# A change to a kernel

A Trainium2 kernel in raw Bass. Each change is traced through the code before it is run; then its result is given, and at the end why.

## The inputs

From the reference program:

~~~python
D_MODEL = 1024
BATCH = 1
SEQ = 256
DEPTH = 2
GRID_W = 64
D_MIX = D_MODEL
GROUP_W = D_MIX // 4
HEAD_DIM = 64
CONV_A_WIDTH = 31
GQA_HEADS = GROUP_W // HEAD_DIM
GQA_KV_HEADS = 2
CHUNK = 128
SGU_GROUPS = GROUP_W // HEAD_DIM
SGU_GROUP_DIM = GROUP_W // SGU_GROUPS
MLA_HEADS = GROUP_W // HEAD_DIM
MLA_Q_LORA = 3 * D_MODEL // 16
MLA_KV_LORA = D_MODEL // 8
MLA_NOPE = 64
MLA_ROPE = 32
MLA_V = GROUP_W // MLA_HEADS
Q_BLOCK = 128
ROPE_THETA = 10000.0
D_FF = 2816
FFN_CONV_WIDTH = 3
DEEPNORM_ALPHA = (2 * DEPTH) ** 0.25
DEEPNORM_BETA = (8 * DEPTH) ** -0.25
LN_EPS = 1e-5
RMS_EPS = 1e-6
SPLIT_SIZES = (2 * GROUP_W,
               GQA_HEADS * HEAD_DIM,
               GQA_KV_HEADS * HEAD_DIM,
               GQA_KV_HEADS * HEAD_DIM,
               2 * GROUP_W,
               MLA_Q_LORA,
               MLA_KV_LORA,
               MLA_ROPE)
D_IN_PROJ = sum(SPLIT_SIZES)
FFN_RESIDUAL = 0.5
SSD_HEADS = 16
SSD_HEAD_DIM = 64
SSD_GROUPS = 2
BLOCK = 128
def setup_inputs(seed=0):
    out = dict(first_inputs(seed))
    for name, value in second_inputs(seed + 1).items():
        if name != "x":
            out[name + "_2"] = value
    return out
def setup_inputs(seed=0):
    import zlib
    import numpy as np
    out = dict(_drawn_inputs(seed))
    spreads = {}
    factors = {'conv_a_b': 6.826,
     'ln_a_g': 8.0,
     'ln_a_b': 8.0,
     'qk_norm_q': 8.0,
     'qk_norm_k': 8.0,
     'sgu_ln_g': 8.0,
     'sgu_ln_b': 8.0,
     'sgu_b': 8.0,
     'mla_q_norm': 8.0,
     'mla_kv_norm': 8.0,
     'ffn_conv_b': 5.047,
     'mem_norm_2': 7.318,
     'mem_knorm_2': 8.0,
     'ssd_conv_b_2': 3.876,
     'attn_bqkv_2': 4.558,
     'attn_qnorm_2': 7.924,
     'attn_knorm_2': 8.0,
     'attn_sinks_2': 117.503,
     'attn_bo_2': 4.145,
     'xattn_norm_2': 8.0,
     'xattn_qnorm_2': 8.0}
    for name, (base, spread) in spreads.items():
        noise = np.random.default_rng([zlib.crc32(name.encode()), seed]).standard_normal(out[name].shape)
        drawn = base * np.exp(spread * noise) if base else spread * noise
        out[name] = __import__('jax').numpy.asarray(drawn.astype(out[name].dtype))
    for name, factor in factors.items():
        out[name] = (out[name] * factor).astype(out[name].dtype)
    return out
~~~

## The kernel

This version passes the check below. Parts that the changes do not touch are left out, as marked.

~~~python
from contextlib import ExitStack
import numpy as np
import concourse.bass as bass
from concourse import mybir
ALU = mybir.AluOpType
ACT = mybir.ActivationFunctionType
F32 = mybir.dt.float32
F32R = mybir.dt.float32r
AX_X = mybir.AxisListType.X
P = 128
T = 256
TT = T // P
D = 1024
KT = D // P
HALF = 512
# ... lines 16 to 18 left out
UNIT = 2048
RING = 3
# ... lines 21 to 34 left out
PICK_ROWS = 80
# ... lines 36 to 47 left out
def constants():
    cols, total = constant_columns()
# ... lines 50 to 56 left out
        half = h // 2
# ... lines 58 to 108 left out
    pick = np.zeros((PICK_ROWS, 16, P))
# ... lines 110 to 145 left out
def weight_units():
# ... lines 147 to 160 left out
    place, landed, q = {}, [0] * RING, 0
# ... lines 162 to 164 left out
        place[name] = (n, n % RING, landed[n % RING], None if raw else q)
# ... lines 166 to 170 left out
    def next(self, sem, k=1):
        key = id(sem)
        self.value[key] = self.value.get(key, 0) + k
        if self.turn is None:
            return self.value[key]
        assert key in self.per, "a semaphore that the loop doesn't declare"
        return self.turn * self.per[key] + self.value[key]
# ... lines 178 to 189 left out
    def claim(self, bank, name):
        self.fills[bank] += 1
        assert name not in self.of, name
        self.of[name] = (bank, self.fills[bank])
        return self.fills[bank]
def attention_heads(kind, buf, l=0):
    heads = []
    if kind == "gqa":
        for h in range(4):
            r, kv = 64 * (h % 2), h // 2
            q, k, v = buf["q"], buf["k"], buf["v"]
            heads.append(dict(
# ... lines 202 to 205 left out
                scale=0.125, h=h))
    elif kind == "mla":
        for h in range(4):
            q, k, v = buf["q"], buf["k"], buf["v"]
            r = 64 * (h % 2)
            heads.append(dict(
# ... lines 212 to 215 left out
                scale=96.0 ** -0.5, h=h))
# ... lines 217 to 228 left out
def mixed_block_kernel(nc, inp, consts, mem_dram, out, upto=None):
    cols, ncols = constant_columns()
    ngroups, prow = parameter_rows()
    place = weight_units()
    names = Names()
    mem_turned = nc.dram_tensor("mem_turned", (TT, P, KT, P), F32, kind="Internal").ap()
    with ExitStack() as ctx:
        def sb(name, shape, dt=F32):
            return ctx.enter_context(nc.sbuf_tensor(name, shape, dt))
        def sem(name):
            return ctx.enter_context(nc.semaphore(name))
        bank = [ctx.enter_context(nc.psum_tensor(f"bank{b}", [P, HALF], F32)) for b in range(8)]
        raw = sb("raw", [P, RING, UNIT])
        w_hi = sb("w_hi", [P, RING, UNIT], F32R)
        w_lo = sb("w_lo", [P, RING, UNIT], F32R)
        x = sb("x", [P, TT, D])
        xt_both = sb("xt_both", [P, KT, 2, T], F32R)
        xt_hi, xt_lo = xt_both[:, :, 0, :], xt_both[:, :, 1, :]
# ... lines 247 to 253 left out
        con = sb("con", [P, cols["pick"][0]])
        par = sb("par", [P, ngroups, P])
        wide = sb("wide", [P, 2, D])
        st = sb("st", [P, 64])
        eps = sb("eps", [P, 4])
        bn = sb("bn", [P, TT, 2, 6])
        mv = sb("mv", [P, TT, 2])
# ... lines 261 to 387 left out
        memx = carve("start", TT, D)
        ident = con[:, cols["ident"][0]:cols["ident"][0] + P]
        def cst(name):
            a, w = cols[name]
            return con[:, a:a + w]
        def par_col(name, i=0):
            g, at, _ = prow[name]
            return par[:, g, at + i:at + i + 1]
        landed = [sem(f"landed{s}") for s in range(RING)]
        hi_ready = sem("hi_ready")
        unit_split = sem("unit_split")
        act_split = sem("act_split")
        xhi_ready = sem("xhi_ready")
# ... lines 401 to 403 left out
        mem_in = sem("mem_in")
        unit_passed = sem("unit_passed")
        bank_full = [sem(f"bank_full{b}") for b in range(8)]
        bank_drained = [sem(f"bank_drained{b}") for b in range(8)]
        ident_in = sem("ident_in")
        const_in = sem("const_in")
        early_in = sem("early_in")
        stage_in = sem("stage_in")
# ... lines 412 to 418 stand in the diff
        small_in = sem("small_in")
        z_ready = sem("z_ready")
        sd_ready = sem("sd_ready")
        var_ready = sem("var_ready")
        center_ready = sem("center_ready")
        silu_ready = sem("silu_ready")
        gate_scaled = sem("gate_scaled")
        half_copied = sem("half_copied")
# ... lines 427 to 465 left out
        xlo_ready = sem("xlo_ready")
# ... lines 467 to 486 left out
        def turned_at(k):
            return 2 * (k // 4) + k % 2, k % 4 // 2
# ... lines 489 to 554 left out
        def _(pe):
            seen = Count()
            mm = pe.matmul
            def claim(b, name):
                n = names.claim(b, name)
                if n >= 2:
                    pe.wait_ge(bank_drained[b], n - 1)
                return bank[b]
# ... lines 563 to 565 left out
            def weights(name, shape):
                q = place[name][3]
                pe.wait_ge(unit_split, q + 1)
# ... lines 569 to 575 left out
            class First:
                def __init__(self):
                    self.due = True
                def __call__(self, ins):
                    if self.due:
                        ins.then_inc(unit_passed, 1)
                    self.due = False
                    return ins
            xt = (xt_hi, xt_lo)
            stream_due = []
            high_due = []
            def high_tile(k):
# ... lines 588 to 590 left out
            def stream_tile(k):
                while stream_due and stream_due[0][0] <= k:
                    name = stream_due.pop(0)[1]
                    if name is None:
                        pe.wait_ge(xlo_ready, seen.next(xlo_ready))
# ... lines 596 to 604 left out
            def token_major(dst, w, tt, c0, n, first, start=True):
                for k in range(KT):
                    stream_tile(k)
# ... lines 608 to 611 left out
            def both_tiles(dst, w, first):
                if not stream_due:
# ... lines 614 to 616 left out
                for k in range(KT):
                    high_tile(k)
                    for j in range(2):
                        for s in range(2):
                            first(mm(dst[:, T * j:T * j + T], w[s][:, k, P * j:P * j + P], xt_hi[:, k, :],
                                     start=k == 0 and j == 0 and s == 0, stop=False, skip_group_check=True))
                for k in range(KT):
                    stream_tile(k)
                    for j in range(2):
                        ins = mm(dst[:, T * j:T * j + T], w[0][:, k, P * j:P * j + P], xt_lo[:, k, :], start=False,
                                 stop=k == KT - 1, skip_group_check=True)
                return ins
            def pair_fm(unit, b, name):
# ... lines 630 to 635 stand in the diff
                first = First()
                for tt in range(TT):
                    ins = token_major(dst[:, 256 * tt:256 * tt + 256], w, tt, 0, 256, first)
                ins.then_inc(bank_full[b], 1)
            def turn(src, tag):
                for b in range(4):
                    claim(b, f"{tag}.t{b}")
# ... lines 643 to 646 left out
            def turn_half(tag, src, tt, h):
                for k in range(4 * h, 4 * h + 4):
                    b, half = turned_at(k)
                    b = names.of[f"{tag}.t{b}"][0]
                    ins = pe.transpose(bank[b][:, T * half + P * tt:T * half + P * tt + P],
                                       src[:, tt, P * k:P * k + P], ident)
                    if tt == TT - 1 and half:
# ... lines 654 to 663 left out
            def value_tiles(part):
                for k in part:
                    ins = mm(bank[4][:, 0:256], m_x[:, k, :], v_w[:, k, :], start=k == 0, stop=k == KT - 1,
                             skip_group_check=True)
# ... lines 668 to 714 left out
            def turned(tag, biased=False):
                assert not stream_due and not high_due
                for k in range(KT):
                    b, half = turned_at(k)
# ... lines 719 to 731 left out
            def out_unit(units, u, halves=None):
# ... lines 733 to 740 left out
                def rows_of(tt, h, parts=(0, 1)):
                    b = 4 + 2 * tt + h
                    for r in parts:
                        for p, (s, v) in enumerate(PASSES):
                            ins = first(mm(bank[b][:, :], act[s][:, u % 2, r, P * tt:P * tt + P],
                                           w[v][:, r, HALF * h:HALF * h + HALF],
# ... lines 747 to 763 left out
            def start():
                pe.wait_ge(ident_in, 16)
                pe.wait_ge(ready, 1)
                def turn_parameters(b, first, groups):
                    claim(b, f"par{first}")
                    for i, g in enumerate(groups):
                        ins = pe.transpose(bank[b][:, P * i:P * i + P], stage[:, g, :], ident)
                    ins.then_inc(bank_full[b], 1)
                pe.wait_ge(early_in, 16 * EARLY_DMAS)
# ... lines 773 to 779 stand in the diff
                mean_squares("mem", x_sq, 1)
                pair_tm("mem4", 2, "memv4")
                mean_squares("mem", x_sq, 2)
                mean_squares("mem", x_sq, 3)
                w = weights("mem5", (KT, 256))
                token_major(claim(3, "memv5")[:, 0:256], w, 0, 0, 256, First()).then_inc(bank_full[3], 1)
                pe.wait_ge(stage_in, 16 * STAGE_DMAS)
                turn_parameters(6, 1, range(1, 5))
# ... lines 788 to 799 left out
            def ffn_any(tag, prev, scaled):
# ... lines 801 to 803 left out
                q0 = place[f"{tag}.gate0"][3]
                def split_unit(k, turns, a):
                    pe.wait_ge(unit_split, q0 + k + 1 if turns is None else turns * 6 + q0 + k + 1)
                    return [w[:, (q0 + k) % RING, :].rearrange("p (a b) -> p a b", a=a) for w in (w_hi, w_lo)]
                def up_pair(k, b, turns):
                    w = split_unit(k, turns, KT)
                    both_tiles(bank[b], w, First()).then_inc(bank_full[b], 1)
# ... lines 811 to 1416 left out
        def _(act):
            seen = Count()
            def step(ins):
                ins.then_inc(act_step, 1)
                act.wait_ge(act_step, seen.next(act_step))
            def full(name):
                b, n = names.of[name]
                act.wait_ge(bank_full[b], n)
                return bank[b]
# ... lines 1426 to 1428 left out
            def drained(name, ins):
                ins.then_inc(bank_drained[names.of[name][0]], 1)
# ... lines 1431 to 1433 left out
            def split():
                q = split_next[0]
                split_next[0] += 1
                slot, value, begun, n = split_waits(q)
                act.wait_ge(landed[slot], value)
                if begun is not None:
                    act.wait_ge(unit_passed, begun)
                copy(w_hi[:, q % RING, 0:n], raw[:, slot, 0:n]).then_inc(hi_ready, 1)
            def split_in_loop(tag, k, turn):
                q = place[f"{tag}.gate0"][3] + k
# ... lines 1444 to 1446 left out
                copy(w_hi[:, q % RING, :], raw[:, slot, :]).then_inc(hi_ready, 1)
            def take_stream(tag, gain, bias=None):
                for k in range(KT):
                    b, half = turned_at(k)
                    src = full(f"{tag}.t{b}")[:, T * half:T * half + T]
                    if half and bias is None:
                        act.wait_ge(xlo_ready, seen.next(xlo_ready))
                    if bias is None:
                        act.activation(xt_hi[:, k, :], src, ACT.Identity, scale=gain(k),
                                       bias=0.0).then_inc(xhi_ready, 1)
                        continue
                    ins = act.activation(xt_raw[:, k, :], src, ACT.Identity, scale=gain(k), bias=bias(k))
                    if half:
                        drained(f"{tag}.t{b}", ins)
                    elif k % 2:
                        ins.then_inc(xhi_ready, 1)
                if bias is not None:
                    seen.next(xlo_ready, 4)
            def out_rows(units):
                for _ in range(units):
                    split()
# ... lines 1468 to 1478 stand in the diff
                    drained(f"par{first}", copy(par[:, first:first + n, :], b[:, 0:P * n]))
# ... lines 1480 to 1487 stand in the diff
                    taken(f"memk{j}")
                    squares(mem_k, j)
                split()
                split()
                key(0)
                split()
                key(1)
                split()
                key(2)
                for tt in range(TT):
                    act.wait_ge(var_ready, seen.next(var_ready))
                    act.activation(sd[:, tt:tt + 1], mv[:, tt, 1:2], ACT.Sqrt, bias=eps[:, 0:1]).then_inc(sd_ready, 1)
                deviation("mem", 0)
                deviation("mem", 1)
# ... lines 1502 to 1506 left out
                deviation("mem", 2)
                deviation("mem", 3)
# ... lines 1509 to 1512 left out
                take_stream("x0", lambda k: par_col("ln_in_g", k), lambda k: par_col("ln_in_b", k))
            def squares(raw, h):
                act.activation(x_sq[:, 2 * h:2 * h + 2, :], raw[:, 2 * h:2 * h + 2, :],
                               ACT.Square).then_inc(sq_ready, 1)
            def deviation(tag, h):
                b = full(f"{tag}.ms{h}")
                drained(f"{tag}.ms{h}", act.activation(x_sd[:, h, :], b[:, 0:T], ACT.Sqrt, bias=eps[:, 1:2]))
# ... lines 1520 to 1524 left out
            def norm(tag, l):
                if tag in ("mix", "ffn"):
                    for tt in range(TT):
                        act.wait_ge(var_ready, seen.next(var_ready))
                        act.activation(sd[:, tt:tt + 1], mv[:, tt, 1:2], ACT.Sqrt,
                                       bias=eps[:, 0:1]).then_inc(sd_ready, 1)
# ... lines 1531 to 1544 left out
                def deviations(t0, t1):
                    act.activation(sd[:, t0:t1], st[:, t0:t1], ACT.Sqrt, scale=1.0 / D,
                                   bias=eps[:, 1:2]).then_inc(sd_ready, 1)
# ... lines 1548 to 1594 left out
            def convffn(l):
                tag = f"conv{l}"
                cw, cb = prow[f"ffn_conv_w{l}a"][0], prow[f"ffn_conv_w{l}b"][0]
                def center(c, src, dst, tile0, turn):
                    for j in range(2):
                        t = tile0 + 2 * c + j
                        at = bass.ds(44 + t, 1) if turn is None else bass.ds(turn * 4 + 44 + t, 1)
                        ins = act.activation(dst[:, c % 2, j, :], src[:, j, :], ACT.Identity,
                                             scale=par[:, cw, at], bias=par[:, cb, at])
# ... lines 1604 to 1637 left out
            def attention(heads, tag, behind={}):
# ... lines 1639 to 1647 left out
                for h, d in enumerate(heads):
                    act.wait_ge(max_ready, seen.next(max_ready))
                    b = full(f"{tag}.s{h}")
                    for t in range(TT):
                        at, n = d["at"][t], d["keys"][t]
                        scale = qscale[:, h, t:t + 1] if d["scale"] is None else d["scale"]
                        ins = act.activation(prob[:, h % 2, at:at + n], b[:, at:at + n], ACT.Exp,
                                             scale=scale, bias=nmax[:, h % 2, t:t + 1],
                                             accum_out=expsum[:, h % 2, t:t + 1])
# ... lines 1657 to 1671 left out
            def mixer(l):
# ... lines 1673 to 1694 left out
                drained(f"{t}.qss", act.activation(g_dev.rearrange("p a b -> p (a b)"), k[:, 0:8], ACT.Sqrt, scale=64.0,
                                                   bias=eps[:, 2:3]))
# ... lines 1697 to 1706 left out
                def exponentials(p, parts=(0, 1)):
                    if 0 in parts:
                        act.wait_ge(max_ready, seen.next(max_ready))
                    for i in parts:
                        b = full(f"{t}.s{p}{i}")
                        for tt in range(TT):
                            scale = g_qs[:, 2 * p + i, tt:tt + 1] if p < 2 else m_qs[:, tt:tt + 1]
                            ins = act.activation(pair_prob[p % 2][:, i, T * tt:T * tt + T], b[:, T * tt:T * tt + T],
                                                 ACT.Exp, scale=scale, bias=p_nmax[:, p % 2, i, tt:tt + 1],
                                                 accum_out=p_expsum[:, p % 2, i, tt:tt + 1])
# ... lines 1717 to 1733 left out
                def activate_a():
                    act.wait_ge(anorm_ready, seen.next(anorm_ready))
                    for j in range(2):
                        ins = act.activation(mix[:, j, :], a_acc[:, j, :], ACT.Silu,
                                             scale=par_col("ln_a_g", 2 * l + j), bias=par_col("ln_a_b", 2 * l + j))
# ... lines 1739 to 1777 left out
            def ssd():
# ... lines 1779 to 1796 left out
                def squares(g):
                    for tt in range(TT):
# ... lines 1799 to 1803 left out
                        act.activation(st[:, 16 + i:17 + i], st[:, 8 + i:9 + i], ACT.Sqrt,
                                       scale=1.0 / HALF, bias=eps[:, 1:2]).then_inc(sd_ready, 1)
                split()
                for j in range(6):
                    split()
                    b = full(f"sx{j}")
                    for e in range(2):
                        k = 2 * j + e
                        ins = act.activation(s_x[:, k, :], b[:, T * e:T * e + T], ACT.Identity,
                                             scale=par_col("ssd_conv_w_2", 36 + k), bias=par_col("ssd_conv_b_2", k))
# ... lines 1814 to 1862 left out
                for k in range(4):
                    b = full(f"spo{k}")
                    for j in range(2):
                        ins = act.activation(mix[:, 8 + 2 * k + j, :], b[:, T * j:T * j + T], ACT.Copy,
                                             scale=par_col("pool_scale_2", 2 * k + j))
# ... lines 1868 to 1872 left out
                for b in (0, 2):
                    full(f"sy.t{b}")
                    for j in range(2):
                        k = 4 * (b // 2) + 2 * j
                        ins = act.activation(mix[:, k, :], bank[b][:, T * j:T * j + T], ACT.Identity,
                                             scale=par_col("ssd_norm_2", k))
# ... lines 1879 to 1883 left out
            def swa():
                def keys():
                    b = full("w4")
                    for i in range(2):
                        ins = act.activation(w_q[:, 8 + i, :], b[:, T * i:T * i + T], ACT.Identity,
                                             bias=par_col("attn_bqkv_2", 8 + i))
# ... lines 1890 to 1895 left out
                def queries(j):
                    b = full(f"w{j}")
                    for i in range(2):
                        k = 2 * j + i
                        ins = act.activation(w_sq[:, 2 + 2 * (j % 2) + i, :], b[:, T * i:T * i + T], ACT.Square,
                                             bias=par_col("attn_bqkv_2", k))
                    ins.then_inc(sq_ready, 1)
                    for i in range(2):
                        k = 2 * j + i
                        ins = act.activation(w_q[:, k, :], b[:, T * i:T * i + T], ACT.Identity,
                                             scale=par_col("attn_qnorm_2"), bias=w_gained[:, k:k + 1])
                    drained(f"w{j}", ins)
                def deviations(j):
                    b = full(f"wss{j}")
                    part = w_sd[:, 2 * j:2 * j + (2 if j < 2 else 4), :, :].rearrange("p a b c -> p (a b c)")
                    drained(f"wss{j}", act.activation(part, b[:, 0:8 if j < 2 else 16], ACT.Sqrt, scale=64.0,
                                                      bias=eps[:, 2:3]))
                def exponentials(p, parts=(0, 1)):
                    if 0 in parts:
                        act.wait_ge(max_ready, seen.next(max_ready))
                    for e in parts:
                        for tt, n, at in ((0, P, 0), (1, T, P)):
                            part = w_prob[:, 2 * (p % 4) + e, at:at + n]
                            act.activation(part, part, ACT.Exp, scale=w_qs[:, p, e, tt:tt + 1],
                                           bias=w_nmax[:, p % 2, e, tt:tt + 1],
                                           accum_out=w_expsum[:, p % 2, e, tt:tt + 1])
                    if 1 not in parts:
                        return
                    for e in range(2):
                        ins = act.activation(w_sinkexp[:, p % 2, e, :], w_nmax[:, p % 2, e, :], ACT.Exp,
                                             bias=w_sink[:, 0, 2 * p + e:2 * p + e + 1])
# ... lines 1927 to 1931 left out
                def result(p):
                    act.wait_ge(even_rows, seen.next(even_rows))
                    b = full(f"w.o{p}")
                    if p >= 4 and p % 2 == 0:
                        act.wait_ge(unit_passed, place[f"swaout{p // 2 - 2}"][0] + 2)
# ... lines 1937 to 1976 left out
            def xattn(l):
                split()
                for j in range(4):
# ... lines 1980 to 1982 left out
                    act.activation(x_sq[:, 2 * j:2 * j + 2, :], b[:, :], ACT.Square).then_inc(query_squared, 1)
                    for c in range(2):
                        ins = act.activation(x_q[:, 2 * j + c, :], b[:, T * c:T * c + T], ACT.Copy,
                                             scale=par_col("xattn_qnorm_2", 2 * l + c))
                    drained(f"xq{l}.{j}", ins)
                act.wait_ge(qsum_ready, seen.next(qsum_ready))
                act.activation(qscale[:, :, :], qscale[:, :, :], ACT.Sqrt).then_inc(sd_ready, 1)
# ... lines 1990 to 1995 left out
        def _(dve):
            seen = Count()
            def step(ins):
                ins.then_inc(vec_step, 1)
                dve.wait_ge(vec_step, seen.next(vec_step))
            def full(name):
                b, n = names.of[name]
                dve.wait_ge(bank_full[b], n)
                return bank[b]
# ... lines 2005 to 2007 left out
            def drained(name, ins):
                ins.then_inc(bank_drained[names.of[name][0]], 1)
            def stt(out, in0, scalar, in1, op0, op1):
                return dve.scalar_tensor_tensor(out=out, in0=in0, scalar=scalar, in1=in1, op0=op0, op1=op1)
# ... lines 2012 to 2021 left out
            def split():
                q = split_next[0]
                split_next[0] += 1
                slot, _, _, n = split_waits(q)
                dve.wait_ge(hi_ready, q + 1)
                tt_(w_lo[:, q % RING, 0:n], raw[:, slot, 0:n], w_hi[:, q % RING, 0:n].bitcast(F32),
                    ALU.subtract).then_inc(unit_split, 1)
            def split_half(i):
                q = split_next[0]
                slot, n = split_waits(q)[0], UNIT // 2
                dve.wait_ge(hi_ready, q + 1)
                part = slice(n * i, n * i + n)
                ins = tt_(w_lo[:, q % RING, part], raw[:, slot, part], w_hi[:, q % RING, part].bitcast(F32), ALU.subtract)
                if i:
                    ins.then_inc(unit_split, 1)
                    split_next[0] += 1
            def split_in_loop(tag, k, turn):
                q = place[f"{tag}.gate0"][3] + k
                slot = split_waits(q)[0]
                dve.wait_ge(hi_ready, turn * 6 + q + 1)
                tt_(w_lo[:, q % RING, :], raw[:, slot, :], w_hi[:, q % RING, :].bitcast(F32),
                    ALU.subtract).then_inc(unit_split, 1)
            def split_operand(side, src):
                step(dve.tensor_copy(act_hi[:, side, :, :], src))
                tt_(act_lo[:, side, :, :], src, act_hi[:, side, :, :].bitcast(F32),
                    ALU.subtract).then_inc(act_split, 1)
            def out_rows(units, written, order=range(8)):
                def pair(u):
                    written[u]()
                    if u >= 2:
                        dve.wait_ge(unit_passed, place[units[u - 2]][0] + 2)
# ... lines 2053 to 2060 left out
            def take_stream(tag, gain, biased=False):
                if biased:
                    rounded_at = seen.next(xround_ready, 4) - 4
                    def high(pair):
                        part, b = slice(2 * pair, 2 * pair + 2), 2 * (pair // 2)
                        if pair % 2 == 0:
                            dve.wait_ge(xhi_ready, seen.next(xhi_ready))
                        else:
                            taken(f"{tag}.t{b}")
                            taken(f"{tag}.t{b + 1}")
                        dve.tensor_copy(xt_hi[:, part, :], xt_raw[:, part, :]).then_inc(xround_ready, 1)
                    def low(pair):
                        part = slice(2 * pair, 2 * pair + 2)
                        dve.wait_ge(xround_ready, rounded_at + pair + 1)
                        tt_(xt_lo[:, part, :], xt_raw[:, part, :], xt_hi[:, part, :].bitcast(F32),
                            ALU.subtract).then_inc(xlo_ready, 1)
                    high(0)
                    low(0)
                    high(1)
                    low(1)
                    high(2)
                    high(3)
                    low(2)
                    low(3)
                    return
                for k in range(KT):
                    b, half = turned_at(k)
                    dve.wait_ge(xhi_ready, seen.next(xhi_ready))
                    src = full(f"{tag}.t{b}")
                    ins = stt(xt_lo[:, k, :], src[:, T * half:T * half + T], gain(k),
                              xt_hi[:, k, :].bitcast(F32), ALU.mult, ALU.subtract)
                    if half:
                        drained(f"{tag}.t{b}", ins)
                    else:
                        ins.then_inc(xlo_ready, 1)
# ... lines 2096 to 2099 left out
            def stats_half(tt, h, src):
                dve.bn_stats(bn[:, tt, h, :], src[:, HALF * h:HALF * h + HALF]).then_inc(vec_step, 1)
                seen.next(vec_step)
            def aggregate(tt):
                dve.wait_ge(vec_step, seen.next(vec_step, 0))
                dve.bn_aggr(mv[:, tt, :], bn[:, tt, :, :]).then_inc(var_ready, 1)
# ... lines 2106 to 2109 left out
            def center_scale(tt, dst, src):
                inverse(tt)
                return dve.tensor_scalar(dst, src, mv[:, tt, 0:1], rs[:, tt:tt + 1], ALU.subtract, ALU.mult)
            def head_norm(tag, h, raw, dst, gain, done):
                taken(f"{tag}.ms{h}")
                step(dve.reciprocal(x_sd[:, h, :], x_sd[:, h, :]))
                for c in range(2):
                    k = 2 * h + c
                    ins = stt(dst[:, k, :], raw[:, k, :], gain(c), x_sd[:, h, :], ALU.mult, ALU.mult)
                ins.then_inc(done, 1)
            def start():
                dve.memset(stage[:, :, :], 0.0).then_inc(stage_clear, 1)
                dve.memset(eps[:, 0:1], LN_EPS)
                dve.memset(eps[:, 1:2], RMS_EPS)
                dve.memset(eps[:, 2:3], 64 * RMS_EPS)
                dve.memset(eps[:, 3:4], 96 * RMS_EPS)
# ... lines 2126 to 2138 stand in the diff
                    if j == 2:
                        for tt in range(TT):
                            dve.wait_ge(x_in, 16 * TT)
                            stats(tt, x[:, tt, :])
                    if j == 3:
                        for tt in range(TT):
                            center_scale(tt, z[:, tt, :], x[:, tt, :]).then_inc(z_ready, 1)
# ... lines 2146 to 2149 left out
                take_stream("x0", None, biased=True)
# ... lines 2151 to 2154 left out
                def cols(name, l):
                    g, at, _ = prow[name]
                    return par[:, g, at + KT * l:at + KT * l + KT]
                tt_(both_g[:, :], cols("ln_ffn_g", 1), cols("ffn1_norm_2", 0), ALU.mult)
                step(tt_(both_b[:, :], cols("ln_ffn_b", 1), cols("ffn1_norm_2", 0), ALU.mult))
            def memory_key(h):
                head_norm("mem", h, mem_k, mem_k, lambda c: par_col("mem_knorm_2", c), mem_ready)
            def residual(tag, l, tt, h):
                name, factor = RESIDUAL[tag, l]
                b = full(f"{name}.{tt}{h}")
                part = x[:, tt, HALF * h:HALF * h + HALF]
# ... lines 2166 to 2182 left out
            def layer_norm(tag, l):
# ... lines 2184 to 2187 left out
                def normed(tt, c0, n):
                    dve.tensor_scalar(z[:, tt, c0:c0 + n], x[:, tt, c0:c0 + n], mv[:, tt, 0:1], rs[:, tt:tt + 1],
                                      ALU.subtract, ALU.mult).then_inc(z_ready, 1)
# ... lines 2191 to 2210 left out
                if (tag, l) == ("ffn", 1):
                    dve.wait_ge(wide_in, 32 * 5)
                    dve.wait_ge(z_ready, seen.next(z_ready, 3))
                    for tt in range(TT):
                        step(tt_(x[:, tt, :], z[:, tt, :], wide[:, 0, :], ALU.mult))
                        tt_(x[:, tt, :], x[:, tt, :], wide[:, 1, :], ALU.add).then_inc(wide_used, 1)
# ... lines 2217 to 2250 left out
            def ffn(kind, l):
# ... lines 2252 to 2261 left out
                def add_halves(dst, what, c, turn):
                    for j in range(2):
# ... lines 2264 to 2266 left out
                        tt_(dst[:, c % 2, j, :], bank[b][:, 0:T], f_low[:, "gu".index(what), j, :],
                            ALU.add).then_inc(bank_drained[b], 1)
# ... lines 2269 to 2299 left out
            def convffn(l):
# ... lines 2301 to 2315 left out
                def sums(c, turn):
                    for j in range(2):
                        b, n = names.of[f"{tag}.g{c}.{j}"]
                        dve.wait_ge(half_copied, seen.next(half_copied))
                        tt_(f_sum[:, j, :], bank[b][:, 0:T], f_low[:, 0, j, :], ALU.add).then_inc(bank_drained[b], 1)
# ... lines 2321 to 2358 left out
                    dve.tensor_scalar(nmax[:, h % 2, :], rmax[:, h % 2, :], -d["scale"], None,
                                      ALU.mult).then_inc(max_ready, 1)
# ... lines 2361 to 2834 left out
        def _(pool):
            seen = Count()
            def step(ins):
                ins.then_inc(pool_step, 1)
                pool.wait_ge(pool_step, seen.next(pool_step))
            def full(name):
                b, n = names.of[name]
                pool.wait_ge(bank_full[b], n)
# ... lines 2843 to 2846 left out
            def apply_wide(next_load, z_count, behind):
                pool.wait_ge(wide_in, seen.next(wide_in, 0))
                pool.wait_ge(z_ready, seen.next(z_ready, z_count))
                pool.wait_ge(unit_split, place[behind][3] + 1)
# ... lines 2851 to 2878 left out
            def start():
# ... lines 2880 to 2882 left out
                pool.wait_ge(xlo_ready, 4)
# ... lines 2884 to 2886 left out
                pool.tensor_tensor(out=m_turned, in0=xt_hi[:, :, :].bitcast(F32), in1=xt_lo[:, :, :].bitcast(F32),
                                   op=ALU.add).then_inc(turned_sum, 1)
# ... lines 2889 to 2918 left out
            def mixer(l):
# ... lines 2920 to 2929 left out
                pool.wait_ge(unit_passed, place[f"out{l}.{OUT_ORDER[1]}"][0] + 1)
# ... lines 2931 to 2934 left out
            def ssd():
                full("sx0")
                pool.wait_ge(wide_in, 32 * WIDE_PICK)
                for half, part in enumerate(pick_parts):
                    pool.tensor_copy(part[0:PICK_ROWS, :], wide[0:PICK_ROWS, half, :]).then_inc(pick_ready, 1)
# ... lines 2940 to 2952 left out
                for k, w in enumerate(POOL_WINDOWS):
# ... lines 2954 to 2969 left out
                    pool.tensor_tensor(out=mix[:, 8 + 2 * k:10 + 2 * k, :], in0=bufs[0][:, :, POOL_PAD:],
                                       in1=p_u[:, :, POOL_PAD:], op=ALU.subtract).then_inc(pool_ready, 1)
# ... lines 2972 to 2974 left out
            def swa():
                full("ffn1.1.g0")
                pool.dma_start(wide[:, 0, :], inp["attn_bo_2"][0].partition_broadcast(P)).then_inc(small_in, 16)
                pool.dma_start(w_bias[0:1, D:D + 256], inp["attn_bqkv_2"][0:1, 1280:1536]).then_inc(small_in, 16)
# ... lines 2979 to 2991 left out
        def _(sp):
            order = list(place)
# ... lines 2994 to 2996 left out
            def slot(name, n):
                s = place[name][1]
                return raw[:, s, 0:KT * n].rearrange("p (k n) -> p k n", k=KT)
            def turn_for(name):
                n = place[name][0]
                if n >= RING:
                    before = order[n - RING]
                    if before in RAW_UNITS:
                        b, k = names.of[RAW_UNITS[before]]
                        sp.wait_ge(bank_full[b], k)
                    else:
                        sp.wait_ge(unit_split, place[before][3] + 1)
                return landed[place[name][1]]
            def columns(name, w, c0, n):
                s = turn_for(name)
                sp.dma_start(slot(name, n), source(w, c0, n)).then_inc(s, 16)
            def rows(name, w, r0, nr=2):
                s = turn_for(name)
# ... lines 3015 to 3021 stand in the diff
                late, sent = stage_loads(False), 0
                for j in range(MEM_UNITS):
                    columns(f"mem{j}", inp["mem_wkv_2"], 256 * j, 256)
                    if j == 2:
                        for tt in range(TT):
                            sp.dma_start(x[:, tt, :], inp["x"][0, P * tt:P * tt + P, :]).then_inc(x_in, 16)
                    if j >= 2:
                        upto_row = STAGE_DMAS * (j - 1) // 4
                        for dst, src in late[sent:upto_row]:
                            sp.dma_start(dst, src).then_inc(stage_in, 16)
                        sent = upto_row
            def mixer(l):
# ... lines 3034 to 3037 left out
                s, k = turn_for(name), place[name][1]
                def heads(w):
                    return w.rearrange("p (h c) -> p h c", h=4)
                for rows_at, m, at in ((0, P, 0), (P, 64, 384)):
                    uq = inp["mla_w_uq"][l, rows_at:rows_at + m, :]
                    sp.dma_start(heads(raw[0:m, k, at:at + 256]), heads(uq)[:, :, 0:64]).then_inc(s, 16)
                    for i in range(2):
                        sp.dma_start(raw[0:m, k, at + 256 + 64 * i:at + 320 + 64 * i].rearrange("p (b c) -> p b c", b=2),
                                     heads(uq)[:, i:4:2, 64:96]).then_inc(s, 16)
                for j in range(2):
                    sp.dma_start(heads(raw[:, k, 768 + 256 * j:1024 + 256 * j]),
# ... lines 3049 to 3053 left out
            def stream_ffn(tag, w_up, w_down):
# ... lines 3055 to 3059 left out
                def load(k, i, dst_rows, src):
                    s = (s0 + k) % RING
                    sp.wait_ge(unit_split, q0 + k - RING + 1 if i is None else i * 6 + q0 + k - RING + 1)
                    sp.dma_start(raw[:, s, :].rearrange("p (a b) -> p a b", a=dst_rows), src).then_inc(landed[s], 16)
# ... lines 3064 to 3098 left out
            def store():
                columns("spare", inp["mem_wkv_2"], 0, 256)
                for tt, h in ORDER:
                    b, n = names.of[f"ffn2.1.{tt}{h}"]
                    sp.wait_ge(bank_drained[b], n)
                    sp.dma_start(out[0, P * tt:P * tt + P, HALF * h:HALF * h + HALF],
                                 x[:, tt, HALF * h:HALF * h + HALF]).then_inc(stored, 16)
                sp.wait_ge(stored, 16 * 2 * TT)
# ... lines 3107 to 3117 left out
def build(nc, arrays, upto=None):
    inp = {n: nc.dram_tensor(f"in_{n}", arrays[f"in_{n}"].shape, F32, kind="ExternalInput").ap() for n in INPUTS}
    consts = nc.dram_tensor("in_constants", arrays["in_constants"].shape, F32, kind="ExternalInput").ap()
# ... lines 3121 to 3132 left out
~~~

## The check

Each version is built for the chip and then run in the instruction-level simulator with its race detector on. The run must end, and the outputs must be finite and agree with the reference within bounds. A version can fail by a data race, a semaphore race, a deadlock, NaN or inf, wrong values, a read of memory that it has not written, or a refusal by the build. The simulator fills memory that was never written with NaN and refuses most reads of bytes that still belong to an earlier tile.

## Change 1, to the kernel above

~~~diff
--- before.py
+++ after.py
@@ -412,7 +412,8 @@
         stage_clear = sem("stage_clear")
         ready = sem("ready")
         x_in = sem("x_in")
-        memx_in = sem("memx_in")
+        memx_in = [sem(f"memx_in{tt}") for tt in range(TT)]
+        memsq_ready = sem("memsq_ready")
         wide_in = sem("wide_in")
         wide_used = sem("wide_used")
         x_done = sem("x_done")
@@ -630,6 +631,28 @@
                 w = weights(unit, (KT, 256))
                 dst = claim(b, name)
                 both_tiles(dst, w, First()).then_inc(bank_full[b], 1)
+            def high_pass_first(unit, b, name):
+                q = place[unit][3]
+                hi, lo = (w[:, q % RING, :].rearrange("p (k n) -> p k n", k=KT) for w in (w_hi, w_lo))
+                dst, first = claim(b, name), First()
+                def one_pass(w, x, arrived, start=False, stop=False):
+                    for k in range(KT):
+                        arrived(k)
+                        for j in range(2):
+                            ins = first(mm(dst[:, T * j:T * j + T], w[:, k, P * j:P * j + P], x[:, k, :],
+                                           start=start and k == 0 and j == 0, stop=stop and k == KT - 1,
+                                           skip_group_check=True))
+                    return ins
+                pe.wait_ge(hi_ready, q + 1)
+                one_pass(hi, xt_hi, high_tile, start=True)
+                if stream_due:
+                    pe.wait_ge(unit_split, q + 1)
+                    one_pass(lo, xt_hi, high_tile)
+                    one_pass(hi, xt_lo, stream_tile, stop=True).then_inc(bank_full[b], 1)
+                else:
+                    one_pass(hi, xt_lo, stream_tile)
+                    pe.wait_ge(unit_split, q + 1)
+                    one_pass(lo, xt_hi, high_tile, stop=True).then_inc(bank_full[b], 1)
             def pair_tm(unit, b, name):
                 w = weights(unit, (KT, 256))
                 dst = claim(b, name)
@@ -773,7 +796,9 @@
                 turn_parameters(0, 0, range(1))
                 turn(memx, "mem")
                 turned("mem")
-                for j in range(4):
+                high_pass_first("mem0", 0, "memk0")
+                high_pass_first("mem1", 1, "memk1")
+                for j in range(2, 4):
                     pair_fm(f"mem{j}", j % 2, f"memk{j}")
                 pe.wait_ge(const_in, 16)
                 mean_squares("mem", x_sq, 0)
@@ -1468,11 +1493,10 @@
             def start():
                 act.dma_start(con[:, 0:P], consts[:, 0:P]).then_inc(ident_in, 16)
                 act.wait_ge(ready, 1)
-                act.wait_ge(memx_in, 16)
-                act.dma_start(con[:, P:], consts[:, P:cols["pick"][0]]).then_inc(const_in, 16)
+                act.activation(st[:, 4:5], eps[:, 1:2], ACT.Sqrt)
                 for tt in range(TT):
-                    step(act.activation(z[:, tt, :], memx[:, tt, :], ACT.Square, accum_out=st[:, tt:tt + 1]))
-                    act.activation(st[:, 2 + tt:3 + tt], st[:, tt:tt + 1], ACT.Sqrt, scale=1.0 / D,
+                    act.wait_ge(memsq_ready, seen.next(memsq_ready))
+                    act.activation(st[:, 2 + tt:3 + tt], st[:, tt:tt + 1], ACT.Sqrt,
                                    bias=eps[:, 1:2]).then_inc(sd_ready, 1)
                 def take_parameters(first, n):
                     b = full(f"par{first}")
@@ -1480,8 +1504,13 @@
                     taken(f"par{first}")
                 take_parameters(0, 1)
                 split()
-                take_stream("mem", lambda k: par_col("mem_norm_2", k))
-                split()
+                for k in range(KT):
+                    b, half = turned_at(k)
+                    src = full(f"mem.t{b}")[:, T * half:T * half + T]
+                    act.activation(xt_hi[:, k, :], src, ACT.Identity, scale=par_col("mem_norm_2", k),
+                                   bias=0.0).then_inc(xhi_ready, 1)
+                split()
+                act.dma_start(con[:, P:], consts[:, P:cols["pick"][0]]).then_inc(const_in, 16)
                 def key(j):
                     b = full(f"memk{j}")
                     drained(f"memk{j}", copy(mem_k[:, 2 * j:2 * j + 2, :], b[:, :]))
@@ -2126,13 +2155,32 @@
                 dve.memset(a_pad[:, :, :], 0.0)
                 dve.memset(zero[:, :], 0.0).then_inc(ready, 1)
                 for tt in range(TT):
+                    dve.wait_ge(memx_in[tt], 16)
+                    for h in range(2):
+                        ins = dve.bn_stats(bn[:, tt, h, :], memx[:, tt, HALF * h:HALF * h + HALF])
+                    step(ins)
+                    step(dve.bn_aggr(mv[:, tt, :], bn[:, tt, :, :]))
+                    stt(st[:, tt:tt + 1], mv[:, tt, 0:1], mv[:, tt, 0:1], mv[:, tt, 1:2], ALU.mult,
+                        ALU.add).then_inc(memsq_ready, 1)
+                for tt in range(TT):
                     dve.wait_ge(sd_ready, seen.next(sd_ready))
                     step(dve.reciprocal(rs[:, tt:tt + 1], st[:, 2 + tt:3 + tt]))
                     dve.tensor_scalar(memx[:, tt, :], memx[:, tt, :], rs[:, tt:tt + 1], None,
                                       ALU.mult).then_inc(z_ready, 1)
                 taken("par0")
                 split()
-                take_stream("mem", lambda k: par_col("mem_norm_2", k))
+                for b0 in range(0, 4, 2):
+                    dve.wait_ge(xhi_ready, seen.next(xhi_ready, 4))
+                    for half in range(2):
+                        for b in (b0, b0 + 1):
+                            k = 2 * b0 + 2 * half + b - b0
+                            src = full(f"mem.t{b}")
+                            ins = stt(xt_lo[:, k, :], src[:, T * half:T * half + T], par_col("mem_norm_2", k),
+                                      xt_hi[:, k, :].bitcast(F32), ALU.mult, ALU.subtract)
+                            if half:
+                                drained(f"mem.t{b}", ins)
+                            else:
+                                ins.then_inc(xlo_ready, 1)
                 split()
                 for j in range(6):
                     split()
@@ -3015,7 +3063,8 @@
                 sp.dma_start(raw[:, place[name][1], 0:nr * w.shape[1]].rearrange("p (r n) -> p r n", r=nr),
                              w[r0:r0 + nr * P, :].rearrange("(r p) n -> p r n", p=P)).then_inc(s, 16)
             def start():
-                sp.dma_start(memx[:, :, :], inp["mem_2"][0].rearrange("(t p) d -> p t d", p=P)).then_inc(memx_in, 16)
+                for tt in range(TT):
+                    sp.dma_start(memx[:, tt, :], inp["mem_2"][0, P * tt:P * tt + P, :]).then_inc(memx_in[tt], 16)
                 sp.wait_ge(stage_clear, 1)
                 for dst, src in stage_loads(True):
                     sp.dma_start(dst, src).then_inc(early_in, 16)
~~~

### Trace

1. The diff, hunk by hunk.
- Semaphores: `memx_in` becomes a list of two; `memsq_ready` is new.
- PE: new `high_pass_first(unit, b, name)`, using `hi_ready`, `unit_split`, `unit_passed`, `bank_full[b]`, w_hi, w_lo, xt_hi, xt_lo.
- PE start: mem0 and mem1 use it on banks 0 and 1; mem2 and mem3 keep `pair_fm`.
- ACT start: the memx wait and the Square passes go; a Sqrt into `st[:, 4:5]` comes; each tt waits `memsq_ready`; the Sqrt loses `scale=1.0 / D`.
- ACT start: `take_stream("mem", ...)` becomes an inline loop over k with no `xlo_ready` wait; the constants DMA moves after the second `split()`.
- DVE start: `bn_stats`, `bn_aggr` and `stt` over memx; its mem stream becomes an inline loop taking `xhi_ready` four at a time.
- SP: memx is loaded by two DMAs, one per row tile.

2. SP and DVE statistics. Row tile tt lands under `memx_in[tt]`, and DVE waits 16 on that same semaphore. Each semaphore has one DMA, so 16 means all landed. `bn_stats` reads 512 columns for h=0 and 1 into `bn[:, tt, h, :]`. `step(ins)` waits on the second; VectorE is strict FIFO, so the first has also finished. `bn_aggr` is stepped too. The stt gives mean*mean + var, the mean square, so dropping `1.0 / D` is right. `st[:, tt:tt+1]` is published by `memsq_ready`; ACT waits 1, then 2. The values agree with the old formula.

3. Does the in-place scaling of memx overtake a reader? ACT no longer reads memx, and the DVE statistics precede `dve.wait_ge(sd_ready, ...)`. ACT writes `st[:, 2:4]`, DVE reads it after `sd_ready` 1 and 2. Closed.

4. The extra Sqrt reads `eps[:, 1:2]` after `ready` reaches 1, which is incremented by a DVE memset after the eps memsets. Column 4 of st lies outside columns 0 to 3 in use here. It is a legal SBUF operand.

5. DVE inline order. For b0=0: k = 0, 1, 2, 3 on banks 0, 1, 0, 1. For b0=2: k = 4, 5, 6, 7 on banks 2, 3, 2, 3. This matches `turned_at`: k=2 is (0,1), k=5 is (3,0), k=7 is (3,1). Increments are `xlo_ready` at k=0,1,4,5 (total 4) and `bank_drained` at k=2,3,6,7, as before. Pool's `wait_ge(xlo_ready, 4)` therefore sees the same point.

6. Do ACT and DVE share a bank in the new mem stream? DVE reads banks 0 and 1 only after `xhi_ready` 4, when ACT has finished k=0..3 and is on banks 2 and 3. DVE reads banks 2 and 3 only after 8. They stay apart, so dropping ACT's wait is safe inside this stream.

7. PE passes. mem0: bank 0 is claimed after DVE drains mem.t0 at k=2. It waits `hi_ready` 1, runs hi x xt_hi, and `start` is set only on k=0, j=0. That clears the bits of the whole bank, so the j=1 half overwrites on first touch. Then comes `unit_split` 1, lo x xt_hi, and hi x xt_lo with `stream_tile`. The three products are the same as in `both_tiles`. mem1: `stream_due` should be empty by then, hence the else branch; it waits `hi_ready` 2, then `unit_split` 2 before w_lo. Each First increments `unit_passed` once, after all matmuls of the former unit. The w_hi slot reuse rule is unchanged.

8. Deadlock? ACT split of mem0 needs only landed data; DVE split needs `hi_ready` 1; ACT then gives 8 `xhi_ready` without waiting for DVE; DVE drains banks 0 to 3; PE proceeds. No cycle appears. The constants DMA is issued before `key(0)`, and PE waits `const_in` 16 after memk3, so it arrives.

9. The removed wait also held a count: `act.wait_ge(xlo_ready, seen.next(xlo_ready))` at half=1, meaning k=2,3,6,7. Formerly ACT's `seen` for `xlo_ready` stood at 4 after mem. Does the new loop advance it? No: it contains no `seen.next(xlo_ready)`. DVE still increments it 4 times. Then x0 runs with a bias: DVE's four `low` calls bring the semaphore to 8, while ACT's `seen.next(xlo_ready, 4)` brings its count to 4 only. Previously it was 8.

10. Next stream without a bias, in `take_stream` of ACT. At k=2 ACT should wait for 9 and now waits for 5; the semaphore already holds 8. At k=3 it is 6, at k=6 it is 7, at k=7 it is 8: all four pass at once. A later such stream again lags by four: its waits of 9 to 12 are met by the former stream.

11. What did those waits order? In that stream DVE at k=0 waits one `xhi_ready` and reads bank 0, columns 0 to 255. ACT, after k=1, goes straight to k=2 and reads bank 0, columns 256 to 511, on the same 128 partitions. Nothing now puts DVE's k=0 read before ACT's k=2 read. The same holds for bank 1 with k=1 and k=3, and for banks 2 and 3. The Trainium skill's page on PSUM states that ScalarE and VectorE on one bank and quadrant at once raise a collision, reads against reads and disjoint columns included.

12. Could another line restore the count? Every printed use on ACT is inside `take_stream`, and the diff adds none. The calls in `norm` are in lines left out. The gain-only branch remains on both engines, and the RMS norms such as `xattn_norm_2` have no bias, so later gain-only streams are expected. PE and DVE keep their own counts, so their waits stay right.

13. Do values or completion suffer? ACT writes xt_hi tiles distinct from those DVE reads, and the wait is weaker, so no hang follows. The fault is only the unordered bank access.

14. Forecast: the mem stage itself looks sound, while ACT's `xlo_ready` count trails by four from there on. The first later gain-only stream should have ACT and DVE reading one PSUM bank unordered, which the race detector should report. The remaining doubt is whether a read-read bank conflict is checked, and what the left-out calls contain.

Verdict before the run: it fails with a data race (chance of passing: 22 in 100).

### Result

The version failed with a data race.

~~~text
PsumBankConflict: PSUM bank conflict (core 0): DVE READ(bank0) and the earlier Activation READ(bank0) both use PSUM bank 0, partitions 0-31, and nothing orders them: the earlier instruction is Activation instruction #542 and engine DVE is only synchronized with Activation instructions through #540.
Prior Instruction I-8154 : ACT Activation wait:S[xlo_ready]>=21 out=[dt.float32r@xt_both_set+1024:[[4096, 128], [1, 256]]] in=[dt.float32@bank0_set+256:[[512, 128], [1, 256]], 0, dt.float32@par_set+402:[[1024, 128], [1, 1]], 0] func=ActivationFunctionType.Identity  update:S[xhi_ready]++1
Current Instruction I-11330 : DVE TensorScalarPtr wait:S[bank_full0]>=57 out=[dt.float32r@xt_both_set+256:[[4096, 128], [1, 256]]] in=[dt.float32@bank0_set:[[512, 128], [1, 256]], dt.float32@par_set+400:[[1024, 128], [1, 1]], dt.float32@xt_both_set:[[4096, 128], [1, 256]]] op0=AluOpType.mult reverse0=False op1=AluOpType.subtract reverse1=False apply_transpose=False is_tensor_scalar_addr=False is_scalar_tensor_tensor=True is_tensor_tensor_scan=False negate_second_output=False  update:S[xlo_ready]++1
~~~

## Trying a fix

Steps 9 to 11 found it. ACT's read at `bank0_set+256` (k=2) waited for `xlo_ready` 21 instead of 25, so DVE's k=0 read at `bank0_set`, waiting `bank_full0` 57, went unordered. Step 10's 5 was too early a stream. The count needs the four dropped advances.

~~~diff
--- before.py
+++ after.py
@@ -1511,4 +1511,5 @@
                                    bias=0.0).then_inc(xhi_ready, 1)
                 split()
+                seen.next(xlo_ready, 4)
                 act.dma_start(con[:, P:], consts[:, P:cols["pick"][0]]).then_inc(const_in, 16)
                 def key(j):
~~~

`seen.next(xlo_ready, 4)` emits no instruction; it restores ACT's count to 4 after mem and 8 after x0. Later gain-only waits then count DVE's own k=0, k=1, k=4 and k=5 increments, as in the version that passed. No cycle is added, since those waits existed before. The other counters of the new mem code balance. What remains is a later fault that the conflict hid, perhaps in a left-out line; the start stage had already run without a report. Chance of passing: 92 in 100.

The patched version passed the check.

The run confirms that the one added line clears the conflict and that no later fault appears in the simulator; the check does not run it on a chip. The patch cures the fault: ACT's later waits on `xlo_ready` again reach DVE's own increments. It emits no instruction, adds no order beyond what the passing kernel had, and gives up no part of the change. The printed lines show no other place to mend.

## Why change 1 failed

The deciding rule comes from the message and from the Trainium skill's PSUM page: two engines must not use one bank and quadrant together, reads of disjoint columns included. Before the change, in a stream without a bias, ACT's wait for `seen.next(xlo_ready)` tied each second-half read to DVE's first-half increment of the same stream. That page measures `PSUM_COLLISION` and wrong read data, so on a chip reads that overlap can raise that error and return wrong data.

The trace in hindsight. The forecast was right. Step 9 decided it by finding that the loop never advances `seen` for `xlo_ready`; step 11 named the exact pair of reads.

Step 10's "now waits for 5; the semaphore already holds 8" supposed that the gain-only stream came straight after x0. The reported stream is a later one, but the lag of four is as stated.

Step 12's "later gain-only streams are expected" rested on left-out calls; the message confirms one. The result also settles step 14's doubt: read against read is checked. The patched version's pass supports steps 2 to 8 in the simulator.

To carry over. When a wait written with a counting call such as `seen.next(...)` is removed because its local ordering is no longer needed, check that the engine's count still advances by the increments that remain, and recompute the first later wait on that semaphore.
